# A change to a kernel

A Trainium2 kernel in raw Bass. Each change is traced through the code before it is run; then its result is given, and at the end why.

## The inputs

From the reference program:

~~~python
D_MODEL = 1024
BATCH = 1
SEQ = 512
DEPTH = 1
N_META = 16
BLOCK = 128
LEAD = BLOCK
FOX_HD = 64
FOX_HEADS = D_MODEL // FOX_HD
FOX_W = FOX_HEADS * FOX_HD
RET_HEADS = 4
RET_DK = D_MODEL // (2 * RET_HEADS)
RET_DV = 2 * RET_DK
RET_QK = RET_HEADS * RET_DK
RET_V = RET_HEADS * RET_DV
D_FF = ((8 * D_MODEL // 3 + 127) // 128) * 128
IN_SIZES = (FOX_W, FOX_W, FOX_W, FOX_HEADS, RET_QK, RET_QK, RET_V, RET_V, D_MODEL, D_MODEL)
N_IN = sum(IN_SIZES)
IN_SPLITS = [int(s) for s in np.cumsum(IN_SIZES)[:-1]]
EPS = 1e-6
GN_EPS = 1e-5
ROPE_BASE = 10000.0
FORGET_BIAS_INIT = 3.0
NEG = -1e30
_first_inputs = first_inputs
_narrow_inputs = first_inputs
CHUNK = 64
EPS_2 = 1e-5
N_BRANCH = 2
GMLP_BLOCK = 128
GMLP_WIDTH = 1024
GMLP_GROUPS = 8
GMLP_GDIM = GMLP_WIDTH // GMLP_GROUPS
SSM_INNER = 2 * D_MODEL
SSM_HEAD_DIM = 64
SSM_HEADS = SSM_INNER // SSM_HEAD_DIM
SSM_GROUPS = 4
SSM_HPG = SSM_HEADS // SSM_GROUPS
SSM_STATE = 128
SSM_CONV = 4
SSM_CHUNK = CHUNK
def setup_inputs(seed=0):
    out = dict(first_inputs(seed))
    for name, value in second_inputs(seed + 1).items():
        if name != "x":
            out[name + "_2"] = value
    for name, value in third_inputs(seed + 2).items():
        if name != "x":
            out[name + "_3"] = value
    return out
def setup_inputs(seed=0):
    import zlib
    import numpy as np
    out = dict(_drawn_inputs(seed))
    spreads = {}
    factors = {}
    for name, (base, spread) in spreads.items():
        noise = np.random.default_rng([zlib.crc32(name.encode()), seed]).standard_normal(out[name].shape)
        drawn = base * np.exp(spread * noise) if base else spread * noise
        out[name] = jnp.asarray(drawn.astype(out[name].dtype))
    for name, factor in factors.items():
        out[name] = (out[name] * factor).astype(out[name].dtype)
    return out
~~~

## The kernel

This version passes the check below. Parts that the changes do not touch are left out, as marked.

~~~python
from contextlib import ExitStack
import numpy as np
import concourse.bass as bass
from concourse import mybir
F32 = mybir.dt.float32
ALU = mybir.AluOpType
ACT = mybir.ActivationFunctionType
AX = mybir.AxisListType
P = 128
T = 512
META = 16
TM = T + META
HALF = TM // 2
NT = T // P
# ... lines 15 to 55 left out
    def wait(self, n=None):
        self.eng.wait_ge(*self.sem(self.n if n is None else n))
# ... lines 58 to 128 left out
        self.ps = ctx.enter_context(nc.psum_tensor("psum", [P, 8 * T], F32))
        self.ident, self.ones, self.head_ones, self.causal = (self.sb(ctx, name, P) for name in ("identity", "ones", "head_ones", "causal_mask"))
# ... lines 131 to 137 left out
    def bank(self, b, width=T, rows=P, at=0):
        return self.ps[0:rows, b * T + at:b * T + at + width]
    def wide(self, b, width, rows=P):
        return self.bank(b, rows=rows) if width == T else self.ps[0:rows, b * T:(b + 2) * T].rearrange("p (h n) -> p h n", n=T)[:, :, 0:HALF]
# ... lines 142 to 146 left out
    def __init__(self, K, X, U, gain, eps, made, width=T, bank=6):
        self.K, self.X, self.U, self.gain, self.eps, self.made, self.width, self.first_bank = K, X, U, gain, eps, made, width, bank
# ... lines 149 to 155 left out
        self.scaled = take(KD)
# ... lines 157 to 174 left out
        act.activation(self.u(c), self.x(c), ACT.Copy, scale=self.gain(c)).then_inc(self.unscaled.h, 1)
# ... lines 176 to 195 left out
        K, own = self.K, self.K.own_act.of(act)
        r = self.r() if self.width == T else split(self.r())
        act.wait_ge(*self.summed(1))
        own(act.activation(r, K.wide(self.first_bank, self.width), ACT.Ln, scale=1.0 / D, bias=K.eps[self.eps][:, :]))
        own.wait()
        act.activation(r, r, ACT.Exp, scale=-0.5).then_inc(self.rooted.h, 1)
# ... lines 202 to 206 left out
        self.squared, self.added, self.summed, self.rooted, self.scaled = take(KD), take(KD - 3), take(1), take(1), take(KD)
# ... lines 208 to 214 left out
        act.activation(self.u(c), self.x(c), ACT.Copy, scale=self.gain(c)).then_inc(self.unscaled.h, 1)
# ... lines 216 to 244 left out
        self.squared, self.added, self.summed, self.rooted, self.scaled = take(KD), take(KD - 3), take(2), take(3), take(KD)
# ... lines 246 to 251 left out
        K = self.K
# ... lines 253 to 259 left out
        act.activation(self.second_square(c), self.x(c), ACT.Square, scale=self.gain(c)).then_inc(self.squared.h, 1)
        if c == 0:
            act.wait_ge(*self.gained(1))
        act.activation(self.u(c), self.x(c), ACT.Copy, scale=self.K.gains[:, c:c + 1]).then_inc(self.unscaled.h, 1)
# ... lines 264 to 283 left out
        K, own, r, second = self.K, self.K.own_act.of(act), self.first_r, self.second_r
        act.wait_ge(*self.summed(1))
        own(act.activation(r, K.bank(6), ACT.Ln, scale=1.0 / D, bias=K.eps[self.eps][:, :]))
        own.wait()
        act.activation(second, r, ACT.Exp, scale=-1.0).then_inc(self.rooted.h, 1)
        act.wait_ge(*self.rooted(1))
        act.activation(r, r, ACT.Exp, scale=-0.5).then_inc(self.rooted.h, 1)
        act.wait_ge(*self.weighed(1))
        own(act.activation(second, second, ACT.Ln, scale=1.0 / D, bias=K.eps[self.second_eps][:, :]))
        own.wait()
        act.activation(second, second, ACT.Exp, scale=-0.5).then_inc(self.rooted.h, 1)
    def scale_dve(self, dve, done):
        K, own, first, second = self.K, self.K.own_dve.of(dve), self.first_r, self.second_r
# ... lines 297 to 309 left out
    def __init__(self, K, X, U, up, down, norm, width=T, conv=None, out=None):
        self.K, self.X, self.U, self.up, self.down, self.norm, self.width, self.conv, self.out = K, X, U, up, down, norm, width, conv, out
# ... lines 312 to 316 left out
        self.one, self.three, self.five, self.copied = (take(self.jobs) for _ in range(4))
# ... lines 318 to 348 left out
        K = self.K
# ... lines 350 to 366 left out
        K, own = self.K, self.K.own_pool.of(pool)
# ... lines 368 to 382 left out
        own = self.K.own_pool.of(pool)
# ... lines 384 to 406 left out
        K, norm, up = self.K, self.norm, self.up
# ... lines 408 to 425 left out
        K, up = self.K, plan is self.up
# ... lines 427 to 546 left out
        K, norm = self.K, self.norm
# ... lines 548 to 575 left out
        own = self.K.own_dve.of(dve)
# ... lines 577 to 591 left out
        K, own = self.K, self.K.own_dve.of(dve)
# ... lines 593 to 600 left out
        before = [own(dve.tensor_scalar(acc[ct], raw[ct], weight[ct][0], vector(K, name_b)(channel[ct]), ALU.mult, ALU.add))
                  for ct in range(2)]
# ... lines 603 to 617 left out
        own, at, up = self.K.own_dve.of(dve), 2 * c * TM, self.up.groups
# ... lines 619 to 633 left out
class Arena:
# ... lines 635 to 643 left out
    def blocks(self, at, count, stride, width, rows=slice(0, P)):
        flat = self.buf[rows, at - at % stride:at - at % stride + count * stride]
        return flat.rearrange("p (x n) -> p x n", n=stride)[:, :, at % stride:at % stride + width]
    def strided(self, at, *dims, rows=slice(0, P)):
        return bass.AP(self.buf, rows.start * self.width + at, [[self.width, rows.stop - rows.start]] + [list(n) for n in dims])
# ... lines 649 to 652 left out
def same(ap, count):
    return ap.unsqueeze(1).to_broadcast([ap.shape[0], count, ap.shape[1]])
# ... lines 655 to 696 left out
    def __init__(self, K, plans, banks, sums_at, parts_at, made=None, after=None, by_token=()):
        self.K, self.banks, self.sums_at, self.parts_at, self.made = K, banks, sums_at, parts_at, made
        self.after, self.by_token = after, by_token
# ... lines 700 to 703 left out
        self.one, self.copied, self.three, self.read_three, self.five, self.read_five = (take(n) for _ in range(6))
# ... lines 705 to 717 left out
    def bank(self, x):
        return by(self.K.bank(self.banks[x]), self.H)
# ... lines 720 to 728 left out
        K, own = self.K, self.K.own_pool.of(pool)
# ... lines 730 to 747 left out
        K, own = self.K, self.K.own_pool.of(pool)
# ... lines 749 to 795 left out
        K = self.K
# ... lines 797 to 847 left out
        own = self.K.own_dve.of(dve)
# ... lines 849 to 864 left out
        own, p = self.K.own_dve.of(dve), self.parts_at
# ... lines 866 to 881 left out
        own, first, H = self.K.own_dve.of(dve), tile * TM, self.H
# ... lines 883 to 896 left out
RET_HEADS = 4
RET_DK = 128
RET_DV = 256
PAIR_UNITS = 2 * NT
# ... lines 901 to 905 left out
JOB = 28
RET_SIDE = len(LATE) * JOB // (4 * RET_HEADS)
class FirstMixer:
    def __init__(self, K, d, tables, X, U, plans, scratch, norm):
        self.K, self.d, self.tables, self.X, self.U, self.plans, self.scratch, self.norm = K, d, tables, X, U, plans, scratch, norm
# ... lines 911 to 926 left out
        A = self.A = Arena(self.K.work, WORK)
# ... lines 928 to 938 left out
        self.meta_min, self.total = A.put(2 * PAIR_UNITS), A.put(2 * PAIR_UNITS)
# ... lines 940 to 946 left out
        self.kz, self.qx, self.st = self.L, self.L + T, self.L + 2 * T
# ... lines 948 to 957 left out
        K = self.K
# ... lines 959 to 970 left out
        A, S, tb = self.A, self.s, self.tables
# ... lines 972 to 978 left out
        A, S, tb = self.A, self.s, self.tables
# ... lines 980 to 1018 left out
        A, S, U = self.A, self.s, self.U
# ... lines 1020 to 1040 left out
        own, side, outs = self.K.own_pool.of(pool), self.side, self.outs
# ... lines 1042 to 1074 left out
        A, S = self.A, self.s
# ... lines 1076 to 1082 left out
        S = self.s
# ... lines 1084 to 1094 left out
        for _ in side:
# ... lines 1096 to 1099 left out
        K, plan = self.K, self.plans["fox_f"]
# ... lines 1101 to 1111 left out
        K, A, S = self.K, self.A, self.s
# ... lines 1113 to 1115 left out
        pe.matmul(K.bank(2, rows=NSA_HEADS), A(self.bucket, NSA_HEADS, rows), A(self.hot + part * T, T, rows), start=True, stop=True)\
          .then_inc(S["line_made"].h, 1)
    def bias_line_dve(self, dve, part):
        K, A, S = self.K, self.A, self.s
# ... lines 1120 to 1122 left out
        K, A, S = self.K, self.A, self.s
# ... lines 1124 to 1137 left out
        K, S, U, plan = self.K, self.s, self.U, self.plans["fox_k"]
# ... lines 1139 to 1160 left out
        K, S = self.K, self.s
# ... lines 1162 to 1168 left out
        K, A, S = self.K, self.A, self.s
# ... lines 1170 to 1175 left out
        S = self.s
# ... lines 1177 to 1183 left out
        for at, _ in enumerate(self.early.job_pe(pe, j, self.u_early, ready if j == 0 else lambda pe, m, p: None)):
# ... lines 1185 to 1195 left out
        K, A, S, plan = self.K, self.A, self.s, self.plans["fox_v"]
# ... lines 1197 to 1212 left out
    def units(self):
        return [(p, h, i) for p in range(FOX_PAIRS) for i in reversed(range(NT)) for h in range(2)]
# ... lines 1215 to 1219 left out
    def attention_pe(self, pe, side):
        K, A, S = self.K, self.A, self.s
        units = self.units()
# ... lines 1223 to 1266 left out
    def scores_pe(self, pe, s):
        K, A, S = self.K, self.A, self.s
        p, _, i = self.units()[s]
# ... lines 1270 to 1280 left out
        K, A, S = self.K, self.A, self.s
# ... lines 1282 to 1300 left out
    def turn_y_pe(self, pe, p):
        K, A, S = self.K, self.A, self.s
        pe.wait_ge(*S["tails"](p + 1))
        pe.wait_ge(*S["meta_copied"](p + 1))
        for t in range(NT):
            last = pe.transpose(K.bank(5, P, P, t * P), A(self.q + p * T + t * P, P), K.ident[:, :])
        last.then_inc(S["y_turned"].h, 1)
# ... lines 1308 to 1535 left out
    def attention_act(self, act):
        K, A, S = self.K, self.A, self.s
        units = self.units()
# ... lines 1539 to 1715 left out
    def attention_dve(self, dve, own):
        K, A, S = self.K, self.A, self.s
        units = self.units()
# ... lines 1719 to 1726 left out
        for s in range(n + 8):
            p, rel = s // PAIR_UNITS, s % PAIR_UNITS
            if s < n:
                _, h, i = units[s]
# ... lines 1731 to 1776 left out
    def total_dve(self, dve, own, p):
        A, S = self.A, self.s
        total = A(self.total + (p % 2) * PAIR_UNITS, PAIR_UNITS)
# ... lines 1780 to 1787 left out
    def tail_dve(self, dve, p):
        A, S = self.A, self.s
        dve.wait_ge(*S["weighed_all"](p + 1))
        dve.tensor_tensor(by(A(self.q + p * T, T), 64), by(self.pair_bank(p), 64),
                          spread(A(self.total + (p % 2) * PAIR_UNITS, PAIR_UNITS), 64), ALU.mult).then_inc(S["tails"].h, 1)
# ... lines 1793 to 1807 left out
    def retention_dve(self, dve, own):
# ... lines 1809 to 1812 left out
        R = [A(self.R + c * RET_DV, RET_DV) for c in range(NT)]
        for h in range(RET_HEADS):
# ... lines 1815 to 1821 left out
            for c in range(1, NT):
                own.wait()
                step = dve.scalar_tensor_tensor(out=R[c], in0=R[c - 1], scalar=A(self.zeta + RET_HEADS + h, 1),
# ... lines 1825 to 1910 left out
TILE = 16
class SecondMixer:
# ... lines 1913 to 2007 left out
    def spread_line(self, sp, j):
# ... lines 2009 to 2012 left out
        sp.dma_start(self.A(self.ab + (j % 2) * 2 * T, 2 * T), rows).then_inc(S["ab1" if j % 2 else "ab0"].h, 16)
# ... lines 2014 to 2028 left out
    def tile_pe(self, pe, place):
# ... lines 2030 to 2037 left out
        for kt in range(KD):
            if place == 0:
                pe.wait_ge(*self.norm.scaled(kt + 1))
# ... lines 2041 to 2063 left out
    def gmlp_first_pe(self, pe, m, p):
        if m in (1, 2, 5) and p == 0:
            pe.wait_ge(*self.was_read(len(self.tiles) - 3 + (1, 2, 5).index(m)))
# ... lines 2067 to 2074 left out
    def share(self, slot):
        total = (len(self.tiles) - self.first["xs"] - 2) * TILE + (len(self.gmlp.jobs) + 1) * JOB
# ... lines 2077 to 2137 left out
    def side_ready_pe(self, pe, name, m, p):
# ... lines 2139 to 2144 left out
        elif name == "w_proj_b":
            if m == 1:
                pe.wait_ge(*S["scaled"](2 * p + 2))
# ... lines 2148 to 2166 left out
    def group_pe(self, pe, g):
# ... lines 2168 to 2174 left out
        else:
            pe.wait_ge(*S["copied"](g - 1))
# ... lines 2177 to 2182 left out
    def turn_pe(self, pe, j):
# ... lines 2184 to 2187 left out
        else:
            pe.wait_ge(*S["copied"](SSM_GROUPS))
# ... lines 2190 to 2240 left out
    def gpsimd(self, pool):
# ... lines 2242 to 2245 left out
        pool.wait_ge(*self.norm.scaled(KD))
# ... lines 2247 to 2270 left out
        for n in range(2, len(D.slots)):
# ... lines 2272 to 2280 left out
            if 0 <= g < SSM_GROUPS:
                pool.wait_ge(*self.plans["w_proj_a"].done(3))
                pool.wait_ge(*S["scaled"](16))
# ... lines 2284 to 2304 left out
    def weight_pool(self, pool, j):
# ... lines 2306 to 2310 left out
        pool.tensor_tensor(seg, seg, same(A(self.cbm + (j // 4) * T, T), 2), ALU.mult).then_inc(S["weighted"].h, 1)
    def scalar(self, act):
# ... lines 2313 to 2327 left out
        for g in range(SSM_GROUPS):
# ... lines 2329 to 2331 left out
            act.activation(A(self.bt + g * T, T), K.bank(self.group_banks(g)[0]), ACT.Copy).then_inc(S["copied"].h, 1)
# ... lines 2333 to 2411 left out
    def decays_act(self, act, j):
# ... lines 2413 to 2416 left out
        act.activation(A(self.ab + at, 2 * T), A(self.ab + at, 2 * T), ACT.Exp).then_inc(S["aged_raw"].h, 1)
# ... lines 2418 to 2456 left out
    def group_root_act(self, act, own, g):
# ... lines 2458 to 2460 left out
        if g > 1:
            act.wait_ge(*S["scaled"](4 * (g - 1)))
# ... lines 2463 to 2612 left out
    def convolve_dve(self, dve, own, place):
# ... lines 2614 to 2619 left out
        for n in range(1, 4):
            own.wait()
            step = dve.scalar_tensor_tensor(out=acc[:, n:T], in0=bank[:, 0:T - n], scalar=tap[n], in1=acc[:, n:T], op0=ALU.mult, op1=ALU.add)
            if n < 3:
                own(step)
            else:
                step.then_inc(*self.read(place))
# ... lines 2627 to 2652 left out
    def aged_dve(self, dve, j):
# ... lines 2654 to 2656 left out
        dve.tensor_tensor(ce, ce, same(A(self.ct + (j // 4) * T, T), 2), ALU.mult).then_inc(S["aged"].h, 1)
# ... lines 2658 to 2681 left out
    def normalize_dve(self, dve, own, g):
        A, S = self.A, self.s
        vn = by(A(self.vn + (g % 2) * T, T), P)
# ... lines 2685 to 2690 left out
        dve.tensor_tensor(vn, vn, self.every_block(self.bias, g), ALU.add).then_inc(S["normed"].h, 1)
# ... lines 2692 to 2701 left out
    def scale_dve(self, dve, j):
# ... lines 2703 to 2705 left out
        for t in range(2 * j - 12, 2 * j - 10):
# ... lines 2707 to 2709 left out
            dve.scalar_tensor_tensor(out=y, in0=y, scalar=self.V("ssm_norm_w_2")(t), in1=A(self.r[g % 2], T), op0=ALU.mult, op1=ALU.mult)\
               .then_inc(S["scaled"].h, 1)
NSA_HEADS = 8
# ... lines 2713 to 2716 left out
CW = 32
# ... lines 2718 to 2723 left out
GATE_W = 3 * NSA_HEADS
RWKV_IN = 14
RWKV_TILES = 4
CHUNK = 64
CHUNKS = T // CHUNK
BLOCKS = 2 * NT
# ... lines 2730 to 2732 left out
class ThirdMixer:
# ... lines 2734 to 2780 left out
    def take_signals(self):
        K = self.K
        self.s = {name: K.sems.take(n) for name, n in dict(
            const_a=16 * 4, const_b=16 * 6, bias_landed=16 * P // LINES, lora_landed=16 * 2, scan_landed=16,
# ... lines 2785 to 2791 left out
            scored=64, scaled=64, probs=64, turned=64, copied=64, weighed=64, tails=8, y_turned=4, y_copied=4,
            c_scored=4, c_biased=4, c_probs=4, c_turned=4, c_copied=4, c_weighed=4, c_tail=4).items()}
# ... lines 2794 to 2800 stand in the diff
            mean=4, squared=4, var=4, inverse=4, lifted=4, logged=2, gate=4, gate_copied=4,
            scaled=4, shifted=4, out=4, out_even=4).items()}
        self.made = K.sems.take(KD)
    def early_sync(self, sp):
        A, S, d, tb = self.A, self.s, self.d, self.tables
        sp.wait_ge(*self.norm.made(KD))
        sp.dma_start(by(A(self.gw, KD * GATE_W), GATE_W),
                       d["w_in_3"][0].rearrange("(k p) n -> p k n", p=P)[:, :, 1280:1280 + GATE_W]).then_inc(S["const_a"].h, 16)
# ... lines 2809 to 2820 left out
    def sync(self, sp):
# ... lines 2822 to 2828 left out
        sp.wait_ge(*S["tails"](8))
        sp.dma_start(A(self.masks, 8 * HEAD), tb["chunk_masks"]).then_inc(S["scan_landed"].h, 16)
        sp.wait_ge(*Z["qt_ready"](4))
        sp.wait_ge(*Z["mt_copied"](4))
        sp.dma_start(A(self.g2, T), d["g2_3"][0]).then_inc(Z["g2_landed"].h, 16)
# ... lines 2834 to 2836 left out
    def gpsimd(self, pool):
# ... lines 2838 to 2856 left out
        for t in range(RWKV_TILES):
            bonus = A(self.bonus + t * T, T)
            pool.wait_ge(*S["bonus_copied"](t + 1))
            pool.wait_ge(*S["rw_ready"](RWKV_ORDER.index(8 + t) + 1))
# ... lines 2861 to 2913 left out
    def nsa_in_pe(self, pe):
# ... lines 2915 to 2926 left out
        for k in range(1, 3):
            plan.wait_full(pe, k)
            for t in range(NT):
                for kt in range(KD):
                    if k == 1 and t == 0:
                        pe.wait_ge(*self.norm.scaled(kt + 1))
# ... lines 2933 to 3032 left out
    def units(self):
        return [(i, jj, j, g, br) for i in range(NT) for jj in range(2) for j in (2 * jj, 2 * jj + 1)
                for g in range(NSA_GROUPS) for br in range(2)]
    def attention_pe(self, pe):
        K, A, S = self.K, self.A, self.s
        units = self.units()
# ... lines 3039 to 3043 left out
        for s in range(n + 3):
            if s < n:
                i, _, j, g, br = units[s]
                pe.wait_ge(*(S["scaled"](s - 1) if s > 1 else S["lora_read"](4)))
                pe.matmul(K.bank(s % 2, (i + 1) * P), A(self.q + j * T + i * P, P), A(self.ks + (2 * g + br) * T, (i + 1) * P),
                          start=True, stop=True).then_inc(S["scored"].h, 1)
            if 2 <= s < n + 2:
# ... lines 3051 to 3053 left out
                if u > 1:
                    pe.wait_ge(*S["copied"](u - 1))
                for t in range(i + 1):
                    last = pe.transpose(K.bank(2 + u % 2, P, P, t * P), A(self.L + (u % 3) * T + t * P, P), K.ident[:, :])
                last.then_inc(S["turned"].h, 1)
            if s >= 3:
                u = s - 3
                i, _, j, g, br = units[u]
                group = u // 8
                pe.wait_ge(*S["copied"](u + 1))
                if u % 8 == 0:
                    pe.wait_ge(*(S["tails"](group - 1) if group > 1 else S["rw_ready"](14)))
                wide = HEAD if u % 8 == 7 else P
                for t in range(i + 1):
                    last = pe.matmul(K.bank(4 + group % 2, wide, P, (u % 8) * HEAD), A(self.pt + (u % 2) * T + t * P, P),
# ... lines 3069 to 3079 stand in the diff
        if part == 0:
            pe.wait_ge(*(S["c_tail"](x) if x else S["rw_ready"](14)))
            for j in range(4):
                last = pe.matmul(K.bank(6, 2 * CW, P, j * 2 * CW), A(self.q + j * T + i * P, P), A(self.kc, 2 * CW), start=True, stop=True)
            last.then_inc(S["c_scored"].h, 1)
        elif part == 1:
            pe.wait_ge(*S["c_probs"](x + 1))
            for g in range(NSA_GROUPS):
                last = pe.transpose(K.bank(6, P, P, (2 + g) * P), A(self.lc + g * P, P), K.ident[:, :])
            last.then_inc(S["c_turned"].h, 1)
        else:
            pe.wait_ge(*S["c_copied"](x + 1))
            for g in range(NSA_GROUPS):
                last = pe.matmul(K.bank(6, 256, P, g * 256), A(self.ptc + g * P, P), A(self.vbd + g * 256, 256), start=True, stop=True)
            last.then_inc(S["c_weighed"].h, 1)
    def turn_y_pe(self, pe, x):
        K, A, S = self.K, self.A, self.s
        pe.wait_ge(*S["tails"](2 * x + 2))
        pe.wait_ge(*(S["y_copied"](x) if x else S["kk_rooted"](4)))
        for f in range(NT):
            last = pe.transpose(K.bank(7, P, P, f * P), A(self.yacc + x * T + f * P, P), K.ident[:, :])
        last.then_inc(S["y_turned"].h, 1)
    def scalar(self, act):
# ... lines 3103 to 3116 left out
        for br in range(2):
            for b in range(2):
# ... lines 3119 to 3123 left out
                act.activation(A.blocks(self.vv + at, 2, 2 * P, P), bank[:, :, P:2 * P], ACT.Copy).then_inc(S["kv_copied"].h, 1)
# ... lines 3125 to 3129 left out
        act.activation(A(self.gates, NT * GATE_W), K.bank(2, NT * GATE_W), ACT.Sigmoid).then_inc(S["gates_read"].h, 1)
# ... lines 3131 to 3204 left out
    def square_kk_act(self, act, t):
        S, f = self.s, self.feature_buffers(t)
        act.wait_ge(*S["rw_ready"](RWKV_ORDER.index(4 + t) + 1))
# ... lines 3208 to 3228 left out
    def attention_act(self, act):
        K, A, S = self.K, self.A, self.s
        units = self.units()
        n = len(units)
        for s in range(n + 2):
            if s >= 2:
# ... lines 3235 to 3239 left out
                act.activation(A(self.pt + (u % 2) * T, (i + 1) * P), K.bank(2 + u % 2, (i + 1) * P), ACT.Copy).then_inc(S["copied"].h, 1)
            if s < n:
                i = units[s][0]
                Ls = A(self.L + (s % 3) * T, (i + 1) * P)
                act.wait_ge(*S["scaled"](s + 1))
                act.activation(Ls, Ls, ACT.Exp, scale=-1.0, bias=A(self.stat_min + s, 1), accum_out=A(self.stat_sum + s, 1))\
                    .then_inc(S["probs"].h, 1)
            step, x = s % 16, s // 16
            if s < n and step == 5:
                act.wait_ge(*S["c_biased"](x + 1))
                seen = by(A(self.lc, 8 * CW), CW)[:, :, 0:8 * x + 7]
                act.activation(seen, seen, ACT.Exp, scale=-SCALE).then_inc(S["c_probs"].h, 1)
            if s < n and step == 8:
                act.wait_ge(*S["c_turned"](x + 1))
# ... lines 3254 to 3260 stand in the diff
        act.activation(A.blocks(self.mixed + x * P, NT, T, P), by(K.bank(7), P), ACT.Copy).then_inc(S["y_copied"].h, 1)
    def vector(self, dve):
# ... lines 3263 to 3346 left out
    def scale_compressed_dve(self, dve, own):
# ... lines 3348 to 3353 left out
        dve.tensor_scalar(by(twice, HEAD), same(x, 2), ms, None, ALU.mult).then_inc(S["kc_scaled"].h, 1)
# ... lines 3355 to 3388 left out
    def attention_dve(self, dve, own):
        K, A, S = self.K, self.A, self.s
        units = self.units()
        n = len(units)
        dve.wait_ge(*S["bias_landed"](16 * P // LINES))
        dve.wait_ge(*S["features"](4))
        for s in range(n + 3):
            if s < n:
                i, _, j, g, br = units[s]
# ... lines 3398 to 3401 left out
                dve.tensor_tensor_reduce(out=A(self.L + (s % 3) * T, w), in0=K.bank(s % 2, w),
                                         in1=A(self.bias + (g * 4 + j) * BIAS_W + (3 - i) * P, w), scale=SCALE, scalar=BIG,
                                         op0=ALU.add, op1=ALU.min, accum_out=A(self.stat_min + s, 1)).then_inc(S["scaled"].h, 1)
# ... lines 3405 to 3414 stand in the diff
        lc = by(A(self.lc, 8 * CW), CW)[:, :, 0:seen]
        low = A(self.cmp_stat, 8)
# ... lines 3417 to 3422 left out
        own(dve.tensor_tensor(lc.rearrange("p (g j) n -> p g j n", g=NSA_GROUPS), scores,
                              bias.rearrange("p (g j) n -> p g j n", g=NSA_GROUPS), ALU.add))
        own.wait()
# ... lines 3426 to 3432 stand in the diff
        dve.wait_ge(*S["c_probs"](x + 1))
        own(dve.tensor_reduce(total, by(A(self.lc, 8 * CW), CW)[:, :, 0:8 * x + 7], AX.X, ALU.add))
        own.wait()
# ... lines 3436 to 3443 stand in the diff
        K, A, S = self.K, self.A, self.s
        i, jj, _, _, _ = self.units()[group * 8]
        scale = A(self.tail, 8)
        dve.wait_ge(*S["weighed"](group * 8 + 8))
        own(dve.reciprocal(scale, A(self.stat_sum + group * 8, 8)))
        own.wait()
        gate = A(self.gates + i * GATE_W, GATE_W).rearrange("p (g j b) -> p j g b", g=NSA_GROUPS, b=3)[:, 2 * jj:2 * jj + 2, :, 1:3]
        scale4 = scale.rearrange("p (j g b) -> p j g b", g=NSA_GROUPS, b=2)
        own(dve.tensor_tensor(scale4, scale4, gate, ALU.mult))
# ... lines 3453 to 3460 stand in the diff
        dve.wait_ge(*S["c_tail"](i + 1))
        y = A(self.yacc + i * T, T).rearrange("p (g j n) -> p j g n", g=NSA_GROUPS, n=HEAD)[:, 2 * jj:2 * jj + 2]
        last = dve.tensor_tensor(y, y, out.rearrange("p (j g b n) -> p j g b n", j=2, g=2, b=2)[:, :, :, 0, :], ALU.add)
        last.then_inc(S["tails"].h, 1)
    def blk(self, at, t, x, stride, rows, width=CHUNK):
        return self.A(at + t * BLOCKS * stride + x * stride, width, rows)
    def pairs(self):
        return [(h, c, e) for c in range(NT) for h, e in ((0, 0), (1, 1), (0, 1), (1, 0))]
    def scan_pool(self, pool):
# ... lines 3470 to 3473 left out
        for t in range(RWKV_TILES):
            ends = spread(A(self.ends + t * CHUNKS, CHUNKS), CHUNK)
            if t > 1:
                pool.wait_ge(*Z["bca_turned"](t - 1))
            pool.tensor_tensor(by(A(self.be[t % 2], T), CHUNK), by(A(self.r + t * T, T), CHUNK), ends, ALU.mult)
            pool.tensor_tensor(by(A(self.ce[t % 2], T), CHUNK), by(A(self.k + t * T, T), CHUNK), ends, ALU.mult).then_inc(Z["be_ready"].h, 1)
        for t in range(RWKV_TILES):
            p = A.blocks(self.si + t * 2 * T, BLOCKS, 2 * CHUNK, CHUNK)
# ... lines 3482 to 3487 stand in the diff
        return bass.AP(self.K.ps, first * T + at, [[8 * T, P], [(second - first) * T, 2], [CHUNK, NT], [1, CHUNK]])
    def heads(self, at, t):
        return self.A.strided(at + t * T, (NT * CHUNK, 2), (CHUNK, NT), (1, CHUNK))
    def masks_of(self, i):
        return self.A(self.masks + i * HEAD, HEAD).unsqueeze(1).unsqueeze(1).to_broadcast([P, 2, NT, HEAD])
# ... lines 3493 to 3499 left out
    def scan_pe(self, pe):
        K, A, S, Z = self.K, self.A, self.s, self.z
        N = range(RWKV_TILES)
        first = [3 * (t % 2) for t in N]
        S_, INV, ST = self.si, self.si + CHUNK, self.st
# ... lines 3505 to 3509 left out
            return lambda x, e: self.blk(ST, t, x, CHUNK, half(e))
        def at_both(t):
# ... lines 3512 to 3533 stand in the diff
                    last = pe.transpose(K.bank(b + 2, P, P, c * P),
                                        A(self.ar + t * T + c * P, P), K.ident[:, :])
                last.then_inc(Z["bca_turned"].h, 1)
# ... lines 3537 to 3542 stand in the diff
                                     A(self.r + t * T + n * CHUNK, CHUNK, half(h)), self.both_of(t, n, h),
                                     start=True, stop=True, skip_group_check=True)
# ... lines 3545 to 3548 left out
                last.then_inc(Z["scb"].h, 1)
            for t in both:
                b = 4 * (t % 2)
                pe.wait_ge(*Z["scb_masked"](t + 1))
# ... lines 3553 to 3557 left out
                last.then_inc(Z["scc"].h, 1)
        for t in N:
# ... lines 3560 to 3565 stand in the diff
            self.product_pe(pe, t, b, at_st(t), at_s(t))
            self.product_pe(pe, t, b + 1, at_s(t), at_st(t)).then_inc(Z["l1"].h, 1)
            pe.wait_ge(*Z["v_copied"](4))
            self.product_pe(pe, t, b + 2, lambda x, e: self.blk(self.ar, t, x, CHUNK, half(e)),
                            lambda x, e: A(self.vn + t * T + (x % NT) * P + (x // NT) * CHUNK, CHUNK, half(e))).then_inc(Z["w0"].h, 1)
        for t in N:
            b = first[t]
            pe.wait_ge(*Z["l1_copied"](t + 1))
            pe.wait_ge(*Z["inv1"](t + 1))
# ... lines 3575 to 3601 left out
        for t in N:
            b = first[t]
            pe.wait_ge(*Z["l4_grown"](t + 1))
            if t < 2:
# ... lines 3606 to 3611 stand in the diff
            pe.wait_ge(*Z["m1_copied"](t + 1))
            pe.wait_ge(*Z["x16"](t + 1))
# ... lines 3614 to 3650 left out
        pe.wait_ge(*S["y_copied"](4))
# ... lines 3652 to 3662 left out
        for t in N:
            if t > 1:
                pe.wait_ge(*Z["y_copied"](t - 1))
# ... lines 3666 to 3690 left out
        for _ in rest:
# ... lines 3692 to 3699 left out
        for k in range(2, plan.slots):
            plan.wait_full(pe, k)
            for ct in range(2 * k, 2 * k + 2):
# ... lines 3703 to 3708 stand in the diff
        return self.K.bank(4 + 2 * (t % 2) + e)
    def transition_pe(self, pe, t):
# ... lines 3711 to 3752 left out
    def early_products_pe(self, pe):
# ... lines 3754 to 3759 left out
        pe.wait_ge(*Z["g2_landed"](16))
# ... lines 3761 to 3771 left out
    def centre_pe(self, pe, t):
        Z = self.z
        pe.wait_ge(*Z["y_copied"](t + 1))
        pe.wait_ge(*(Z["lifted"](t - 1) if t > 1 else Z["y_copied"](3)))
        pe.matmul(self.K.bank(4 + t % 2), self.A(self.centre, P), self.A(self.st + t * T, T), start=True, stop=True).then_inc(Z["mean"].h, 1)
    def variance_pe(self, pe, t):
        Z = self.z
        pe.wait_ge(*Z["squared"](t + 1))
        pe.wait_ge(*(Z["logged"](1) if t > 1 else Z["y_copied"](4)))
# ... lines 3781 to 3783 left out
    def scale(self, t):
        return self.A(self.si + t * T, T)
    def scan_act(self, act):
        K, A, S, Z = self.K, self.A, self.s, self.z
        N = range(RWKV_TILES)
        first = [3 * (t % 2) for t in N]
        def copy(dst, src, name):
            act.activation(dst, src, ACT.Copy).then_inc(Z[name].h, 1)
        def s_of(t):
# ... lines 3793 to 3799 stand in the diff
            act.activation(self.U[:, self.bn + t * T:self.bn + (t + 1) * T], K.bank(b), ACT.Copy)
# ... lines 3801 to 3806 stand in the diff
            act.wait_ge(*Z["inv1"](t + 1))
            act.activation(s_of(t), by(K.bank(b), CHUNK), ACT.Copy)
            copy(A(self.st + t * T, T), K.bank(b + 1), "l1_copied")
            act.wait_ge(*Z["w0"](t + 1))
            copy(A(self.v + t * T, T), K.bank(b + 2), "w0_copied")
        for t in N:
# ... lines 3813 to 3815 left out
            copy(A(self.st + t * T, T), K.bank(b + 2), "l2_copied")
        for t in N:
            act.wait_ge(*Z["l3"](t + 1))
            copy(A(self.st + t * T, T), K.bank(first[t] + 1), "l3_copied")
# ... lines 3820 to 3841 left out
        for t in N:
            act.wait_ge(*Z["lifted"](t + 1))
            act.activation(self.square(t), A(self.st + t * T, T), ACT.Square).then_inc(Z["squared"].h, 1)
# ... lines 3845 to 3852 left out
    def scan_dve(self, dve):
# ... lines 3854 to 3858 left out
        def inv_of(t):
            return A.blocks(self.si + t * 2 * T + CHUNK, BLOCKS, 2 * CHUNK, CHUNK)
        def s_of(t):
            return A.blocks(self.si + t * 2 * T, BLOCKS, 2 * CHUNK, CHUNK)
        def grow(t, bank, name):
            dve.tensor_tensor(inv_of(t), inv_of(t), bank, ALU.add).then_inc(Z[name].h, 1)
        dve.wait_ge(*S["scan_landed"](16))
        for both in (N[0:2], N[2:4]):
            for t in both:
                b = 4 * (t % 2)
                dve.wait_ge(*Z["scb"](t + 1))
                dve.tensor_tensor(A.two(self.si + t * 2 * T, self.rr + t * 2 * T, BLOCKS, 2 * CHUNK, CHUNK),
                                  K.ps[:, b * T:(b + 2) * T].rearrange("p (x b n) -> p x b n", b=2, n=CHUNK),
                                  mask(0, 2).rearrange("p x (b n) -> p x b n", n=CHUNK), ALU.mult).then_inc(Z["scb_masked"].h, 1)
# ... lines 3873 to 3883 stand in the diff
                   .then_inc(Z["scc_masked"].h, 1)
        for t in N:
# ... lines 3886 to 3905 left out
        for t in N:
# ... lines 3907 to 3910 left out
            dve.tensor_tensor(r, r, self.bank_pair(b, b + 1, NT * CHUNK), ALU.add).then_inc(Z["qt_ready"].h, 1)
# ... lines 3912 to 3924 left out
        for t in N:
            dve.wait_ge(*Z["mean"](t + 1))
            dve.tensor_copy(A(self.st + t * T, T), K.bank(4 + t % 2)).then_inc(Z["lifted"].h, 1)
        for t in N:
# ... lines 3929 to 3931 left out
            dve.scalar_tensor_tensor(out=y, in0=y, scalar=V("ln_x_w_3")(t), in1=self.scale(t), op0=ALU.mult, op1=ALU.mult)\
               .then_inc(Z["scaled"].h, 1)
            dve.wait_ge(*S["bonus_ready"](t + 1))
            dve.wait_ge(*Z["scaled"](t + 1))
# ... lines 3936 to 4019 left out
def three_blocks_kernel(nc, d, tables, columns, scratch, sums, out):
    with ExitStack() as ctx:
# ... lines 4022 to 4050 left out
        def _(sp):
# ... lines 4052 to 4060 left out
        def _(pool):
# ... lines 4062 to 4073 left out
        def _(pe):
# ... lines 4075 to 4083 left out
        def _(act):
# ... lines 4085 to 4098 left out
        def _(dve):
# ... lines 4100 to 4108 left out
def shape_tables():
# ... lines 4110 to 4126 left out
    masks = [near[0] & (fr < to), fr <= to, fr < to, fr <= to, near[0] & (fr > to), near[1] & ~near[0] & (fr > to),
# ... lines 4128 to 4173 left out
~~~

## The check

Each version is built for the chip and then run in the instruction-level simulator with its race detector on. The run must end, and the outputs must be finite and agree with the reference within bounds. A version can fail by a data race, a semaphore race, a deadlock, NaN or inf, wrong values, a read of memory that it has not written, or a refusal by the build. The simulator fills memory that was never written with NaN and refuses most reads of bytes that still belong to an earlier tile. The race detector takes semaphore waits and drains, with what follows from them, as order. Queue order serves between TensorE's matmuls and transposes, except in the row-tile case below; on another engine it does not order a compute instruction's write after an earlier compute instruction's read, whatever the distance. It also counts as data races, when nothing orders them, two engines on one PSUM bank and 32-partition quadrant, reads included; two matmuls from different row tiles of one tiling mode into one bank and quadrant; and two Pool instructions in which different Q7 cores both read or both write the same 16 partitions, the cores being counted from each operand's start partition. A wait on an engine's compute instruction covers its earlier compute instructions. Most reads of SBUF or PSUM bytes last written under another tensor's name are refused, padding included.

## Change 1, to the kernel above

~~~diff
--- before.py
+++ after.py
@@ -2794,7 +2794,7 @@
     def take_scan_signals(self):
         K = self.K
         self.z = {name: K.sems.take(n) for name, n in dict(
-            g2_landed=16, be_ready=4, v_turned=4, v_copied=4, bca_turned=4, bca_copied=4, scb=4, scb_masked=4, ab_masked=4, scc=4, scc_masked=4,
+            g2_landed=16, be_ready=4, v_turned=4, v_copied=4, bca_turned=4, bca_copied=4, scb=4, scb_masked=4, ab_masked=4, ab_copied=4, rk_masked=4, scc=4, scc_masked=4,
             inv1=4, w0=4, w0_copied=4, l1=4, l1_copied=4, l2=4, l2_copied=4, l2_grown=4, l3=4, l3_copied=4, l3_grown=4, l4=4, l4_grown=4,
             m1=4, m1_copied=4, x16=4, m2=4, m2_grown=4, m3=4, m3_copied=4, x32=4, m4=4, m4_grown=4, gu=4, gu_copied=4,
             mt_copied=4, qt=4, qt_ready=4, fed=4, chained=24, state=28, y_started=4, y_done=4, y_copied=4,
@@ -3069,11 +3069,10 @@
                                      A(self.vv + t * 2 * P + br * P + g * HEAD, wide), start=t == 0, stop=t == i)
                 last.then_inc(S["weighed"].h, 1)
             step = s % 16
-            if s < n and step in (3, 6, 9):
-                self.compressed_pe(pe, s // 16, (3, 6, 9).index(step))
+            if s < n and step in (3, 7, 10):
+                self.compressed_pe(pe, s // 16, (3, 7, 10).index(step))
             if s >= 16 and step == 13:
                 self.turn_y_pe(pe, s // 16 - 1)
-        self.turn_y_pe(pe, NT - 1)
     def compressed_pe(self, pe, x, part):
         K, A, S = self.K, self.A, self.s
         i = x
@@ -3254,7 +3253,6 @@
                 act.activation(A(self.ptc, 2 * P), K.bank(6, 2 * P, P, 2 * P), ACT.Copy).then_inc(S["c_copied"].h, 1)
             if s >= 16 and step == 15:
                 self.copy_y_act(act, x - 1)
-        self.copy_y_act(act, NT - 1)
     def copy_y_act(self, act, x):
         K, A, S = self.K, self.A, self.s
         act.wait_ge(*S["y_turned"](x + 1))
@@ -3405,10 +3403,16 @@
             step, x = s % 16, s // 16
             if s < n and step == 4:
                 self.compressed_scores_dve(dve, own, x)
-            if s < n and step == 10:
+            if s < n and step == 9:
+                self.compressed_scale_dve(dve, own, x)
+            if s < n and step == 11:
                 self.compressed_tail_dve(dve, own, x)
-            if s >= 10 and (s - 10) % 8 == 0:
-                self.tail_dve(dve, own, (s - 10) // 8)
+            if s >= 12 and s % 8 == 4:
+                self.tail_dve(dve, own, (s - 12) // 8)
+            if s >= 12 and s % 8 == 5:
+                self.add_tail_dve(dve, own, (s - 13) // 8)
+        self.tail_dve(dve, own, n // 8 - 1)
+        self.add_tail_dve(dve, own, n // 8 - 1)
     def compressed_scores_dve(self, dve, own, x):
         K, A, S = self.K, self.A, self.s
         i, seen = x, 8 * x + 7
@@ -3426,7 +3430,7 @@
         own(dve.tensor_reduce(low, lc, AX.X, ALU.min))
         own.wait()
         dve.tensor_tensor(lc, lc, spread(low, seen), ALU.subtract).then_inc(S["c_biased"].h, 1)
-    def compressed_tail_dve(self, dve, own, x):
+    def compressed_scale_dve(self, dve, own, x):
         K, A, S = self.K, self.A, self.s
         i = x
         total, scale = A(self.cmp_stat + 8, 8), A(self.cmp_stat + 16, 8)
@@ -3436,8 +3440,11 @@
         own(dve.reciprocal(total, total))
         own.wait()
         dve.wait_ge(*S["gates_read"](2))
-        own(dve.tensor_tensor(scale, total, A(self.gates + i * GATE_W, GATE_W)[:, 0:GATE_W:3], ALU.mult))
-        own.wait()
+        self.compressed_scaled = own(dve.tensor_tensor(scale, total, A(self.gates + i * GATE_W, GATE_W)[:, 0:GATE_W:3], ALU.mult))
+    def compressed_tail_dve(self, dve, own, x):
+        K, A, S = self.K, self.A, self.s
+        i, scale = x, A(self.cmp_stat + 16, 8)
+        own.wait(self.compressed_scaled)
         dve.wait_ge(*S["c_weighed"](x + 1))
         dve.tensor_tensor(by(A(self.yacc + i * T, T), HEAD), by(K.bank(6), HEAD), spread(scale, HEAD), ALU.mult).then_inc(S["c_tail"].h, 1)
     def tail_dve(self, dve, own, group):
@@ -3453,8 +3460,12 @@
         own.wait()
         out = A(self.tmp, T)
         own(dve.tensor_tensor(by(out, HEAD), by(K.bank(4 + group % 2), HEAD), spread(scale, HEAD), ALU.mult))
-        at_tail = own.n
-        own.wait()
+        self.tail_scaled = own.n
+    def add_tail_dve(self, dve, own, group):
+        A, S = self.A, self.s
+        i, jj, _, _, _ = self.units()[group * 8]
+        out = A(self.tmp, T)
+        own.wait(self.tail_scaled)
         parts = out.rearrange("p (x b n) -> p x b n", b=2, n=HEAD)
         own(dve.tensor_tensor(parts[:, :, 0, :], parts[:, :, 0, :], parts[:, :, 1, :], ALU.add))
         own.wait()
@@ -3482,6 +3493,13 @@
             pool.wait_ge(*Z["scb_masked"](t + 1))
             pool.tensor_tensor(A.blocks(self.si + t * 2 * T + CHUNK, BLOCKS, 2 * CHUNK, CHUNK), p, same(A(self.masks + 7 * HEAD, HEAD), BLOCKS),
                                ALU.add).then_inc(Z["inv1"].h, 1)
+            if t % 2:
+                for x in (t - 1, t):
+                    ab = A.strided(self.ab_at(x), (NT * CHUNK, 2), (CHUNK, NT), (1, CHUNK))
+                    pool.wait_ge(*Z["ab_copied"](x + 1))
+                    pool.wait_ge(*Z["scc"](x + 1))
+                    pool.tensor_tensor(self.heads(self.r, x), ab, self.masks_of(5), ALU.mult)
+                    pool.tensor_tensor(self.heads(self.k, x), ab, self.masks_of(6), ALU.mult).then_inc(Z["rk_masked"].h, 1)
     def both_of(self, t, n, h):
         return self.A.strided(self.ar + t * T + n * CHUNK, (4 * T, 2), (1, CHUNK), rows=half(h))
     def bank_pair(self, first, second, at=0):
@@ -3512,22 +3530,23 @@
             return lambda x, e: self.blk(S_, t, x, 2 * CHUNK, half(e), 2 * CHUNK)
         pe.wait_ge(*S["rw_ready"](14))
         for t in N:
-            pe.wait_ge(*(S["c_tail"](4), S["y_copied"](4), Z["v_copied"](1), Z["v_copied"](2))[t])
+            pe.wait_ge(*(S["c_tail"](4), S["scaled"](64), S["scaled"](64), S["copied"](64))[t])
             for c in range(NT):
-                last = pe.transpose(K.bank(6 + t % 2, P, P, c * P), A(self.v + t * T + c * P, P), K.ident[:, :])
+                last = pe.transpose(K.bank(self.v_bank(t), P, P, c * P), A(self.v + t * T + c * P, P), K.ident[:, :])
             last.then_inc(Z["v_turned"].h, 1)
-        pe.wait_ge(*S["copied"](64))
-        pe.wait_ge(*S["tails"](8))
         for first_of_pair in (0, 2):
             both = (first_of_pair, first_of_pair + 1)
             for t in both:
                 b = 4 * (t % 2)
                 pe.wait_ge(*Z["be_ready"](t + 1))
+                if t == 0:
+                    pe.wait_ge(*Z["v_copied"](4))
                 if t == 1:
-                    pe.wait_ge(*Z["v_copied"](4))
+                    self.turn_y_pe(pe, NT - 1)
                 if t > 1:
                     pe.wait_ge(*Z["scc_masked"](t - 1))
                     pe.wait_ge(*Z["ab_masked"](t - 1))
+                    pe.wait_ge(*Z["ab_copied"](t - 1))
                 for c in range(NT):
                     pe.transpose(K.bank(b, P, P, c * P), A(self.be[t % 2] + c * P, P), K.ident[:, :])
                     pe.transpose(K.bank(b + 1, P, P, c * P), A(self.ce[t % 2] + c * P, P), K.ident[:, :])
@@ -3537,6 +3556,8 @@
             for t in both:
                 b = 4 * (t % 2)
                 pe.wait_ge(*Z["bca_copied"](t + 1))
+                if t == 1:
+                    pe.wait_ge(*S["y_copied"](4))
                 for h, c, e in self.pairs():
                     n = 2 * c + e
                     last = pe.matmul(K.ps[half(e), (b + h) * T + c * P:(b + h) * T + (c + 1) * P],
@@ -3560,6 +3581,7 @@
             b = first[t]
             pe.wait_ge(*Z["scc_masked"](min(t + 3, 4)))
             pe.wait_ge(*Z["ab_masked"](min(t + 3, 4)))
+            pe.wait_ge(*Z["ab_copied"](min(t + 3, 4)))
             if t > 1:
                 pe.wait_ge(*Z["l1_copied"](t - 1))
                 pe.wait_ge(*Z["w0_copied"](t - 1))
@@ -3606,6 +3628,7 @@
                 pe.wait_ge(*Z["l3_grown"](t + 3))
             else:
                 pe.wait_ge(*Z["m1_copied"](t - 1))
+            pe.wait_ge(*Z["rk_masked"](t + 1))
             self.product_pe(pe, t, b, lambda x, e: self.blk(self.r, t, x, CHUNK, half(e)), at_inv(t)).then_inc(Z["m1"].h, 1)
         for t in N:
             b = first[t]
@@ -3703,6 +3726,10 @@
                 for kt in range(KD):
                     last = self.out_product_pe(pe, ct, kt)
                 last.then_inc(*((K.stream.used, 1) if ct % 2 else (Z["out_even"].h, 1)))
+    def ab_at(self, t):
+        return self.lc if t % 2 else self.vn + 4 * T
+    def v_bank(self, t):
+        return (6, 0, 1, 2)[t]
     def chain_bank(self, t):
         return self.K.bank((6, 7, 4, 5)[t])
     def y_bank(self, t, e):
@@ -3793,7 +3820,7 @@
             return A.blocks(self.si + t * 2 * T, BLOCKS, 2 * CHUNK, CHUNK)
         for t in N:
             act.wait_ge(*Z["v_turned"](t + 1))
-            copy(A(self.vn + t * T, T), K.bank(6 + t % 2), "v_copied")
+            copy(A(self.vn + t * T, T), K.bank(self.v_bank(t)), "v_copied")
         for t in N:
             b = 4 * (t % 2)
             act.wait_ge(*Z["bca_turned"](t + 1))
@@ -3801,6 +3828,14 @@
             act.activation(self.U[:, self.cn + t * T:self.cn + (t + 1) * T], K.bank(b + 1), ACT.Copy)
             copy(A(self.an + t * T, T).rearrange("p (h c n) -> p c h n", h=2, n=CHUNK),
                  K.bank(b + 2).rearrange("p (c h n) -> p c h n", h=2, n=CHUNK), "bca_copied")
+            if t == 0:
+                self.copy_y_act(act, NT - 1)
+            if t % 2:
+                for x in (t - 1, t):
+                    act.wait_ge(*Z["scb"](x + 1))
+                    if x > 1:
+                        act.wait_ge(*Z["rk_masked"](x - 1))
+                    copy(A.strided(self.ab_at(x), (NT * CHUNK, 2), (CHUNK, NT), (1, CHUNK)), self.bank_pair(4 * (x % 2) + 2, 4 * (x % 2) + 3), "ab_copied")
         for t in N:
             b = first[t]
             act.wait_ge(*Z["l1"](t + 1))
@@ -3873,11 +3908,8 @@
             for t in both:
                 b = 4 * (t % 2)
                 ab = self.bank_pair(b + 2, b + 3)
-                dve.tensor_tensor(self.heads(self.st, t), ab, self.masks_of(4), ALU.mult)
+                dve.tensor_tensor(self.heads(self.st, t), ab, self.masks_of(4), ALU.mult).then_inc(Z["ab_masked"].h, 1)
                 dve.wait_ge(*Z["scc"](t + 1))
-                dve.wait_ge(*Z["be_ready"](t + 1))
-                dve.tensor_tensor(self.heads(self.r, t), ab, self.masks_of(5), ALU.mult)
-                dve.tensor_tensor(self.heads(self.k, t), ab, self.masks_of(6), ALU.mult).then_inc(Z["ab_masked"].h, 1)
                 products = K.ps[:, b * T:(b + 2) * T].rearrange("p (x b n) -> p b x n", b=2, n=CHUNK)
                 dve.tensor_tensor(by(A(self.ar + t * T, T), CHUNK), products[:, 0], mask(2), ALU.mult)
                 dve.tensor_tensor(A.blocks(self.rr + t * 2 * T + CHUNK, BLOCKS, 2 * CHUNK, CHUNK), products[:, 1], mask(3), ALU.mult)\
~~~

### Trace

1. The diff, hunk by hunk.
- take_scan_signals: adds `ab_copied=4` and `rk_masked=4`.
- attention_pe: compressed steps become 3, 7, 10; the closing `turn_y_pe(NT-1)` goes.
- attention_act: the closing `copy_y_act(NT-1)` goes.
- attention_dve: compressed scale at step 9, compressed tail at 11, tails at s%8==4, adds at s%8==5, and one of each after the loop.
- compressed_tail_dve is split around `cmp_stat + 16`, and tail_dve around `tmp`.
- Pool: after inv1 of odd t, it makes `r` and `k` from an SBUF copy of ab.
- scan_pe: v goes to banks 6, 0, 1, 2 with new waits; the last y turn is placed at t == 1; waits on ab_copied and rk_masked are added.
- Helpers ab_at (`lc`, `vn + 4 * T`) and v_bank are added.
- scan_act: v banks change, the last y copy comes after t == 0, and ab is copied from banks b+2 and b+3.
- scan_dve: the `r` and `k` products and the be_ready wait go; ab_masked now sits on the `st` product.

2. Compressed chain, x = 0. PE scores at s=3, DVE biases at 4, ACT exponentiates at 5, PE turns at 7 on `c_probs`(1), ACT copies at 8 on `c_turned`(1), PE weighs at 10 on `c_copied`(1), DVE finishes at 11 on `c_weighed`(1). DVE step 9 needs `c_probs`(1) and `gates_read`(2). For x = 3 the steps are 51 to 59. The next scores wait `c_tail`(x), so bank 6 is free. No cycle appears. `own.wait(self.compressed_scaled)` uses what `own` returns. The line `before = [own(...)...]` keeps that return too, but its definition is left out.

3. Tail counts. The loop runs s = 0..66. Tails fall at 12, 20, ..., 60, groups 0 to 6; adds at 13, ..., 61, groups 0 to 6. The two calls after the loop take group 7, so tails reaches 8. PE at u=16 (s=19) waits tails(1), which comes at DVE s=13. At u=56 (s=59) it waits tails(6), raised by the add of group 5 at s=53. Both close without a cycle.

4. Does a later `tmp` write cross the previous add's read? Group g's tail first does the own reciprocal and `own.wait()`, a wait on a later DVE instruction, which covers the previous add. The reciprocal's write of `self.tail` follows a product that add_tail waited for with `own.wait(self.tail_scaled)`. The same cover serves `scale` in cmp_stat: the next x's scores perform own waits before step 9 writes it. Ordered.

5. V transposes. Bank 6 waits c_tail(4). Banks 0 and 1 were read by the DVE reduce, closed by scaled(64). Bank 2 was read by the ACT copy, closed by copied(64), which also frees bank 3. The first pair's t = 0 waits v_copied(4) before it rewrites banks 0, 1, 2. At t = 1, turn_y_pe(3) waits tails(8), which frees banks 4 and 5, and y_copied(3), which frees bank 7. Bank 6 is free by v_copied.

6. Does the moved y turn deadlock? ACT does v_copied 1 to 4, then waits bca_turned(1) and copies, then waits y_turned(4). PE reaches that turn after bca_turned(1), needing only be_ready(2), tails(8) and y_copied(3). ACT then raises y_copied(4), waits bca_turned(2), copies, and waits scb(1). PE's scb for t = 0 needs bca_copied(1); for t = 1 it needs bca_copied(2) and y_copied(4), both raised before ACT's ab copies. No cycle. The y_copied(4) wait also stands before the scb matmuls that write bank 7.

7. Pool part. After t = 1, Pool waits ab_copied(1) and scc(1). Its operands are SBUF, which is legal for an engine that cannot touch PSUM. Writing `r` after the be products read it: PE's bca transposes waited be_ready, scb follows, scc follows that, and Pool waits scc(x+1). The removed DVE be_ready wait has no remaining `r` or `k` write to protect there. PE's m1 product waits rk_masked(t+1). ACT's reuse of the two ab buffers for x = 2, 3 waits rk_masked(1), rk_masked(2). Those Pool operations need scc(2) at most, so no cycle.

8. Buffer space for ab. Each copy spans 2·256 = 512 columns, while `lc` is used as 8·32 = 256 columns. What follows `lc`, and what lies at `vn + 4 * T`, is fixed in layout lines left out, so no finding rests on it.

9. ACT's new read of PSUM. For x = 0 and 1:
`act.wait_ge(*Z["scb"](x + 1))`, then `copy(..., self.bank_pair(4 * (x % 2) + 2, 4 * (x % 2) + 3), "ab_copied")`.
x = 0 reads banks 2 and 3 on all 128 partitions; x = 1 reads banks 6 and 7. The helper `copy` is one activation with an increment and no wait.
DVE, for the same t: it waits scb(t+1) and does scb_masked on banks b and b+1. Then in the second loop, `ab = self.bank_pair(b + 2, b + 3)` and `dve.tensor_tensor(self.heads(self.st, t), ab, self.masks_of(4), ALU.mult).then_inc(Z["ab_masked"].h, 1)`. For t = 0 that is banks 2 and 3, for t = 1 banks 6 and 7. Do two engines read one bank with nothing between them?

10. Test by looking for an edge in either direction.
- DVE read before ACT read: ACT would need a wait reached through ab_masked(1) or something later on DVE. Its waits up to the copy of x = 0 are v_turned, bca_turned(1), y_turned(4), bca_turned(2) and scb(1). PE's part before scb(1) waits rw_ready(14), c_tail(4), scaled(64), copied(64), be_ready, v_copied, tails(8), y_copied(3) and bca_copied; none follows DVE's ab read. PE's waits on ab_masked and scc_masked begin only at t > 1.
- ACT read before DVE read: DVE would need ab_copied(1), directly or through another engine. Its waits before the st product are scan_landed, scb(1) and scb(2). PE raises scb(2) after y_copied(4) and bca_copied(2), both of which ACT raises before its ab copy. No ab_copied edge enters.
The DVE lines between the scb_masked loop and this product are printed consecutively, so no wait is hidden there. Before the change, DVE was the only reader of these banks in the printed scan code.

11. The Trainium skill's PSUM page says that ScalarE and VectorE reads of one bank and quadrant at the same time raise PSUM_COLLISION, reads against reads included. The check counts that pair too. Both start from scb and both cover every quadrant. The second pair repeats it: ACT's x = 2 waits scb(3) and rk_masked(1), which stem from pair 0, while DVE reads banks 2 and 3 for t = 2 with no ab_copied(3) wait.

12. PE's later reuse of these banks is guarded on both sides, by ab_masked(t-1) and ab_copied(t-1) at t > 1 and by both at min(t+3, 4) before l1. Those waits order PE after the two readers and leave the readers unordered.

13. Weighing. The moved y turn, tails and Pool work close. The unseen placement of ab_at is only possible trouble. The missing edge between the DVE mask product and the ACT copy on banks 2 and 3 (then 6 and 7) exists on every schedule, and it is met at the first pair. The forecast is a data race in the form of a PSUM bank conflict.

Verdict before the run: it fails with a data race (chance of passing: 7 in 100).

### Result

The version failed with a data race.

~~~text
PsumBankConflict: PSUM bank conflict (core 0): DVE READ(psum) and the earlier Activation READ(psum) both use PSUM bank 2, partitions 0-31, and nothing orders them: the earlier instruction is Activation instruction #1001 and engine DVE is only synchronized with Activation instructions through #1000.
Prior Instruction I-17912 : ACT Activation wait:S[stage_signal_66]>=11 out=[dt.float32@work_set+29696:[[35200, 128], [1, 512]]] in=[dt.float32@psum_set+1024:[[4096, 128], [512, 2], [1, 256]], 0, 1, 0] func=ActivationFunctionType.Copy  update:S[stage_signal_69]++1
Current Instruction I-22829 : DVE TensorTensor out=[dt.float32@work_set+2048:[[35200, 128], [1, 512]]] in=[dt.float32@psum_set+1024:[[4096, 128], [512, 2], [1, 256]], dt.float32@work_set+32883:[[35200, 128], [0, 2], [0, 4], [1, 64]]] op=AluOpType.mult  update:S[stage_signal_68]++1
~~~

## Trying a fix

Steps 9 to 11 found this: Activation #1001 is ACT's ab_copied copy, DVE I-22829 the `self.st` product, both at psum_set+1024, bank 2. DVE knows Activation only through #1000. Waiting for ab_copied(t+1) before that product, inside the loop, covers banks 2, 3, 6 and 7 in both pairs.

~~~diff
--- before.py
+++ after.py
@@ -3909,4 +3909,5 @@
                 b = 4 * (t % 2)
                 ab = self.bank_pair(b + 2, b + 3)
+                dve.wait_ge(*Z["ab_copied"](t + 1))
                 dve.tensor_tensor(self.heads(self.st, t), ab, self.masks_of(4), ALU.mult).then_inc(Z["ab_masked"].h, 1)
                 dve.wait_ge(*Z["scc"](t + 1))
~~~

The wait puts each DVE read after the ACT copy of the same banks. ACT's copies need scb and, in the second pair, rk_masked(1) and (2), which follow scc(1) and (2); DVE has already raised the scb_masked counts these need, so no cycle closes. The remaining risk is a race or overwritten buffer behind the unseen extent of `lc` and `vn + 4 * T`, hidden until now. Chance of passing: 82 in 100.

The patched version passed the check.

The pass confirms that the missing DVE-ACT order was the fault, and that `lc` and `vn + 4 * T`, the forecast's open risk, bring none that the check meets. The patched version was not run on a chip. The wait cures the fault and keeps the change. The overlap of the two reads that it rules out is the fault itself. It also ties DVE's products for t = 2 and 3 to rk_masked(1) and rk_masked(2), through ACT's waits. ACT waiting for `ab_masked` before its copy is another place, untried.

## Why change 1 failed

The rule is in the message and in the Trainium skill's PSUM page: ScalarE and VectorE reads of one bank and quadrant at the same time collide, and mostly return wrong data. A chip is open to harm whenever the two reads overlap; not run. Before the change no ACT instruction copied these ab products, so the DVE line needed no order against one.

The trace in hindsight. The forecast was right. Step 10 decided it: scb(2) covers bca_copied(2) and not the ab copy after it.
Step 10 has one false sentence, "Before the change, DVE was the only reader of these banks in the printed scan code". ACT already read bank b + 2 for `"bca_copied"` and banks 6 and 7 for `"v_copied"`; DVE was the only reader of the ab products.
Step 8 left the placement of ab open because layout lines are left out; the patched version keeps both places and passes. Step 11 is wrong that both of ACT's waits for x = 2 stem from pair 0: `rk_masked`(1) does, but scb(3) comes from PE's second pair. Neither follows DVE's read for t = 2, so its conclusion stands. The failing run stopped before that second pair; the patched version's wait stands inside the loop and orders it too.

To carry over. When a change adds an engine's read of PSUM, look for an order between it and every other engine's access to the same bank and 32-partition quadrant, reads included and whichever columns they use. The order may come from a wait on either side or through a third engine. A shared wait on the producing matmul orders neither reader after the other.
